# A change to a kernel

A Trainium2 kernel in raw Bass. Each change is traced through the code before it is run; then its result is given, and at the end why.

## The inputs

From the reference program:

~~~python
D_MODEL = 2048
BATCH = 1
SEQ = 256
DEPTH = 1
CHUNK = 64
EPS = 1e-6
ATTN_HEADS = 16
ATTN_KV_HEADS = 2
ATTN_HEAD_DIM = 64
ATTN_GROUP = ATTN_HEADS // ATTN_KV_HEADS
ATTN_WIDTH = ATTN_HEADS * ATTN_HEAD_DIM
ATTN_KV_WIDTH = ATTN_KV_HEADS * ATTN_HEAD_DIM
WINDOW = 128
WINDOW_CHUNKS = WINDOW // CHUNK
HG_WIDTH = D_MODEL - ATTN_WIDTH
HG_EXPAND = 128
HG_HEADS = HG_WIDTH // HG_EXPAND
HG_KEY_DIM = HG_EXPAND
HG_VAL_DIM = HG_WIDTH // HG_HEADS
HG_KEY_WIDTH = HG_HEADS * HG_KEY_DIM
D_MIX = ATTN_WIDTH + HG_WIDTH
D_FF = 5632
CONV_WIDTH = 3
SPLIT_SIZES = (ATTN_WIDTH, ATTN_KV_WIDTH, ATTN_KV_WIDTH, HG_KEY_WIDTH, HG_KEY_WIDTH, HG_WIDTH, HG_WIDTH)
SPLIT_POINTS = tuple(int(s) for s in np.cumsum(SPLIT_SIZES)[:-1])
D_IN_PROJ = int(sum(SPLIT_SIZES))
kernel_name = "hybrid_swa_hgrn2_convffn"
_drawn_inputs = setup_inputs
def setup_inputs(seed: int = 0) -> dict:
    key = jax.random.key(seed)
    ks = jax.random.split(key, 16)
    nrm = jax.random.normal
    return {
        "x": nrm(ks[0], (BATCH, SEQ, D_MODEL), jnp.float32),
        "attn_norm": 1.0 + 0.02 * nrm(ks[1], (DEPTH, D_MODEL), jnp.float32),
        "w_in": nrm(ks[2], (DEPTH, D_MODEL, D_IN_PROJ), jnp.float32) * D_MODEL ** -0.5,
        "q_norm": 1.0 + 0.02 * nrm(ks[3], (DEPTH, ATTN_HEAD_DIM), jnp.float32),
        "k_norm": 1.0 + 0.02 * nrm(ks[4], (DEPTH, ATTN_HEAD_DIM), jnp.float32),
        "attn_sinks": 0.5 * nrm(ks[5], (DEPTH, ATTN_HEADS), jnp.float32),
        "hg_lb_logits": 0.5 * nrm(ks[6], (DEPTH + 1, HG_KEY_WIDTH), jnp.float32),
        "hg_norm": 1.0 + 0.02 * nrm(ks[7], (DEPTH, HG_VAL_DIM), jnp.float32),
        "w_out": nrm(ks[8], (DEPTH, D_MIX, D_MODEL), jnp.float32) * D_MIX ** -0.5,
        "ffn_norm": 1.0 + 0.02 * nrm(ks[9], (DEPTH, D_MODEL), jnp.float32),
        "w_ffn_up": nrm(ks[10], (DEPTH, D_MODEL, 2 * D_FF), jnp.float32) * D_MODEL ** -0.5,
        "ffn_conv_w": nrm(ks[11], (DEPTH, CONV_WIDTH, 2 * D_FF), jnp.float32) * CONV_WIDTH ** -0.5,
        "ffn_conv_b": 0.01 * nrm(ks[12], (DEPTH, 2 * D_FF), jnp.float32),
        "w_ffn_down": nrm(ks[13], (DEPTH, D_FF, D_MODEL), jnp.float32) * D_FF ** -0.5,
    }
def setup_inputs(seed=0):
    import zlib
    import numpy as np
    out = dict(_drawn_inputs(seed))
    spreads = {}
    factors = {'attn_norm': 3.967,
     'q_norm': 8.0,
     'k_norm': 8.0,
     'attn_sinks': 8.0,
     'hg_norm': 6.236,
     'ffn_norm': 11.593,
     'ffn_conv_b': 24.499}
    for name, (base, spread) in spreads.items():
        noise = np.random.default_rng([zlib.crc32(name.encode()), seed]).standard_normal(out[name].shape)
        drawn = base * np.exp(spread * noise) if base else spread * noise
        out[name] = __import__('jax').numpy.asarray(drawn.astype(out[name].dtype))
    for name, factor in factors.items():
        out[name] = (out[name] * factor).astype(out[name].dtype)
    return out
~~~

## The kernel

This version passes the check below. Parts that the changes do not touch are left out, as marked.

~~~python
import concourse.bass as bass
from concourse import mybir
from contextlib import ExitStack
F32 = mybir.dt.float32
F32R = mybir.dt.float32r
I32 = mybir.dt.int32
ACT = mybir.ActivationFunctionType
ALU = mybir.AluOpType
AX = mybir.AxisListType.X
P = 128
D_MODEL, SEQ, CHUNK = 2048, 256, 64
EPS = 1e-6
# ... lines 13 to 18 left out
RING = 4
# ... lines 20 to 23 left out
GT = 512
Q_GROUPS = HEADS * HEAD_DIM // GC
# ... lines 26 to 38 left out
OUT_GROUPS = D_MODEL // GT
COLUMN_TILES = [slice(0, HALF), slice(HALF, P)]
NARROW_TILES = [slice(k, k + NARROW) for k in range(0, P, NARROW)]
CHUNKS = KT // 4
Q_F0 = 1 + Q_GROUPS
QUADS_OUT = KT // 8
Q_OUT = Q_F0 + 4 * PAIRS
Q_UP = Q_OUT + QUADS_OUT * OUT_GROUPS
# ... lines 47 to 59 stand in the diff
K_PAIR_AT = [[SEVEN_ORDER[SEVEN_AT[pair].index(at)] if at in SEVEN_AT[pair] else SEVENS + EIGHT_AT[pair].index(at)
              for at in range(QUADRUPLES)] for pair in range(COLUMN_PAIRS)]
ADDED_BEHIND = (23, "a")
MERGE_BEHIND = [(22, "a"), (43, "b")]
OLD_RING = 4
SLOTS = 4
SMALL_SLOT = SLOTS - 1
def slots_in_turn():
    slot_of, turn = [None] * OLD_RING, 0
    for kind in KINDS[OLD_RING:]:
        if kind in "CD":
            slot_of.append(SMALL_SLOT)
        else:
            slot_of.append(turn % SMALL_SLOT)
            turn += 1
# ... lines 75 to 81 stand in the diff
G_DOWN = G_UP + 2 * UP_GROUPS
KEYS = 2 * P
PENALTIES = 12
FAR = -1e34
ROW = P * 4
EXP_MAX = 2.0 ** 62
FORGET_MIN = 2.0 ** -63
def hybrid_layer(nc, x, attn_norm, w_in, q_norm, k_norm, sinks, lb_logits, hg_norm, w_out,
                 ffn_norm, w_up, conv_w, conv_b, w_down, out):
    ctx = ExitStack()
    with ctx:
        def sb(name, shape, dt=F32):
            return ctx.enter_context(nc.sbuf_tensor(name, shape, dt))
        def sem(name):
            return ctx.enter_context(nc.semaphore(name))
# ... lines 97 to 128 left out
        partial_of_p7 = nc.alloc_sbuf_tensor_at("partial_of_p7", [P, GT], F32, offset=consts_start)[:, :]
        assert consts_start + GT * 4 <= nc.sbuf_base
# ... lines 131 to 165 left out
        C = sb_at(place, "C", [P, 2, 2, SEQ])
# ... lines 167 to 216 left out
        sums_in_dram = nc.dram_tensor("s_parked", (P, PARKED_SUMS * 2 * 3 * P), F32)
        sums_in_dram_v = sums_in_dram.ap().rearrange("p (s n m) -> p s n m", n=2, m=3 * P)
        x2 = sb_at(list(small), "x2", [P, TT, 2 * GT])
        def sb_blocks(name, first, n, dt=F32):
            return sb_at([hs_region[0] + first * GT * 4, nc.sbuf_base], name, [P, n, GT], dt)
        def raw_and_lo(name, first, n):
            return sb_blocks(name, first, n), sb_blocks(name + "_lo", first, n, F32R)
        slots = [raw_and_lo("slot0", 0, 7), raw_and_lo("slot1", 7, 7), raw_and_lo("slot2", 32, 7)]
# ... lines 225 to 232 stand in the diff
        loaded = [sem(f"loaded{i}") for i in range(RING)]
        units_hi = sem("units_hi")
        units_split = sem("units_split")
        units_used = sem("units_used")
        groups_evacuated = sem("groups_evacuated")
        x_loaded = [sem(f"x_loaded{t}") for t in range(TT)]
# ... lines 239 to 279 left out
        o_made, o_squared, o_ln, o_rs = sem("o_made"), sem("o_squared"), sem("o_ln"), sem("o_rs")
        o_gated, o_turned, hg_hi, hg_lo = sem("o_gated"), sem("o_turned"), sem("hg_hi"), sem("hg_lo")
        u_cleared, tap2, tap1, tap0 = sem("u_cleared"), sem("tap2"), sem("tap1"), sem("tap0")
        silu_a, ab_made, gated_hi, gated_lo = (
            sem("silu_a"), sem("ab_made"), sem("gated_hi"), sem("gated_lo"))
        summed_step, s_made, s_rounded, s_split = (
            sem("summed_step"), sem("s_made"), sem("s_rounded"), sem("s_split"))
# ... lines 287 to 292 stand in the diff
        partial_copied, partial_step, q5_added, merged = (
            sem("partial_copied"), sem("partial_step"), sem("q5_added"), sem("merged"))
        banks_merged = sem("banks_merged")
        bank_done, out_added = sem("bank_done"), sem("out_added")
        stored = sem("stored")
        w_in_v = w_in.rearrange("(k p) n -> p k n", p=P)
        w_ig_v = w_in[:, COL_HI:COL_HG + HG_HEADS * HG_DIM].rearrange("(k p) (a n) -> p k a n", p=P, a=2)
# ... lines 300 to 312 left out
        banks_att = [high_banks if quad % 2 else low_banks for quad in range(Q_F0 + 1)]
# ... lines 314 to 322 left out
        IG_QUADS = [Q_F0 + 4 * j + c for j in range(PAIRS) for c in (2, 3)]
        OF_I, OF_G = slice(0, GC), slice(GC, 2 * GC)
        CROSS, WITHIN = slice(P, 2 * P), 2 * P
        def loads_until(quad):
            if isinstance(quad, int):
                return quad + 1 + sum(q <= quad for q in IG_QUADS)
            return quad + 1 + len(IG_QUADS)
        def level_columns(l):
            return l // 4, (l % 4) * P
        def q_of(pair, at):
            return pair * QUADRUPLES + at
        def is_seven(pair, at):
# ... lines 335 to 340 stand in the diff
            return Q_DOWN * RING + sum(len(pieces_of(n)) for n in range(q)) + "abc".index(piece)
        def last_piece_in(q, piece, same_place, blocks):
            last = []
            for n in range(*blocks(q, piece).indices(7)):
                users = [piece_number(m, p) for m in range(OLD_RING, q) if same_place(m) for p in pieces_of(m)
                         if n in range(*blocks(m, p).indices(7))]
# ... lines 347 to 349 left out
        def raw_piece_before(q, piece):
            return last_piece_in(q, piece, lambda m: SLOT_OF[m] == SLOT_OF[q], raw_blocks_of)
        def hi_piece_before(q, piece):
            return last_piece_in(q, piece, lambda m: m % HI_SLOTS == q % HI_SLOTS, blocks_of)
        LAST_OLD = piece_number(OLD_RING - 1, "b")
        def blocks_of(q, piece):
            if is_seven(*divmod(q, QUADRUPLES)):
                return {"a": slice(0, 2), "b": slice(2, 5), "c": slice(5, 7)}[piece]
            if KINDS[q] in "Dd":
                return {"a": slice(3, 5), "b": slice(5, 7)}[piece]
            return {"a": slice(0, 2), "b": slice(5, 7)}[piece]
        def raw_blocks_of(q, piece):
            if SLOT_OF[q] == SMALL_SLOT:
                return {"a": slice(0, 2), "b": slice(2, 4)}[piece]
            return blocks_of(q, piece)
        def slot_of(q, piece, as_lo):
            if SLOT_OF[q] == SMALL_SLOT:
                return slot3["ab".index(piece)][as_lo][:, :, :]
            return slots[SLOT_OF[q]][as_lo][:, blocks_of(q, piece), :]
        def raw_of(q, piece):
            return slot_of(q, piece, 0)
        def lo_slot(q, piece):
            return slot_of(q, piece, 1)
        def hi_slot(q, piece):
            return hi_slots[q % HI_SLOTS][:, blocks_of(q, piece), :]
        def in_large_slot(q):
            return KINDS[q] in "cd"
        def loaded_of(q, piece):
            return (four_loaded if in_large_slot(q) else down_loaded)[piece][SLOT_OF[q]]
        def down_loads(q):
            n = sum(is_seven(*divmod(m, QUADRUPLES)) + 1 for m in range(OLD_RING, q + 1)
                    if SLOT_OF[m] == SLOT_OF[q] and in_large_slot(m) == in_large_slot(q))
# ... lines 382 to 384 left out
        def wait_until_used(engine, number):
            engine.wait_ge(units_used, number + 1 + RING)
# ... lines 387 to 395 left out
        def bank_p7(pair):
            return sums_of[1 - pair][3]
        def out_columns(pair, b):
            return slice((2 * pair + b) * GT, (2 * pair + b + 1) * GT)
        def out_both(pair):
            return slice(2 * pair * GT, 2 * (pair + 1) * GT)
# ... lines 402 to 408 stand in the diff
        AS_MERGED = [(1, 0), (0, 0), (0, 1), (1, 1)]
        LAST_BANKS = [(b, t) for b in range(2) for t in range(TT)]
        def halves(ap, width):
            v = ap.rearrange("p (n two w) -> p n two w", two=2, w=width)
            return v[:, :, 0, :], v[:, :, 1, :]
        block = ctx.enter_context(nc.Block())
        @block.sync
        def _(sp):
            def load_unit(quad, i, view, row, rows_n, col, cols_n):
                sp.wait_ge(units_split, quad * RING + i + 1)
                sp.dma_start(raw[:, i, :].rearrange("p (k n) -> p k n", k=rows_n),
# ... lines 420 to 423 left out
            for t in range(TT):
                sp.dma_start(xt[:, t, :], x_v[:, t, :]).then_inc(x_loaded[t], 16)
            for half, loads in enumerate((half_loaded, loaded[0])):
                sp.dma_start(raw[:, 0, half * HALF_UNIT:(half + 1) * HALF_UNIT].rearrange("p (k n) -> p k n", k=2),
# ... lines 428 to 430 left out
            sp.dma_start(rows[LB:LB + 2 * HG_HEADS, 0, :], lb_logits.rearrange("l (h c) -> (l h) c", c=P))\
                .then_inc(small_loaded, 16)
            for i in range(2):
                c = slice(i * HEAD_DIM, (i + 1) * HEAD_DIM)
                sp.dma_start(rows[Q_GAIN:Q_GAIN + 1, 0, c], q_norm).then_inc(small_loaded, 16)
                sp.dma_start(rows[K_GAIN:K_GAIN + 1, 0, c], k_norm).then_inc(small_loaded, 16)
            sp.dma_start(rows[HG_GAIN:HG_GAIN + 1, 0, :], hg_norm).then_inc(small_loaded, 16)
            sp.dma_start(rows[0:N_CONV, 1, :], conv_b.rearrange("a (r c) -> (a r) c", c=P))\
                .then_inc(conv_loaded, 16)
            for tap in range(CONV):
                sp.dma_start(rows[0:N_CONV, 2 + tap, :],
                             conv_w[tap:tap + 1, :].rearrange("a (r c) -> (a r) c", c=P))\
                    .then_inc(conv_loaded, 16)
            sp.dma_start(sink[:, :], sinks.broadcast_to([P, HEADS])).then_inc(conv_loaded, 16)
            with sp.Fori(0, Q_GROUPS) as g:
                load_channels(g + 1, w_in_v, g * GC + COL_Q)
            def load_i_and_g(quad, j):
                for u in range(2 * RING):
                    q, i = quad + u // RING, u % RING
                    sp.wait_ge(units_split, q * RING + i + 1)
                    for k in range(2):
                        sp.dma_start(raw[:, i, k * GT:(k + 1) * GT].rearrange("p (a n) -> p a n", a=2),
                                     w_ig_v[:, 2 * u + k, :, bass.ds(j * GC, GC)]).then_inc(loaded[i], 16)
            load_channels(Q_F0, w_in_v, COL_HF)
            load_channels(Q_F0 + 1, w_in_v, COL_HQ)
            with sp.Fori(0, PAIRS - 1) as j:
                load_i_and_g(j * 4 + Q_F0 + 2, j)
                load_channels(j * 4 + Q_F0 + 4, w_in_v, j * GC + COL_HF + GC)
                load_channels(j * 4 + Q_F0 + 5, w_in_v, j * GC + COL_HQ + GC)
            load_i_and_g(Q_OUT - 2, PAIRS - 1)
            with sp.Fori(0, OUT_GROUPS) as n:
                for c in range(QUADS_OUT):
                    for i in range(RING):
                        load_unit(n * QUADS_OUT + Q_OUT + c, i, w_out_v, 8 * c + 2 * i, 2, n * GT, GT)
            with sp.Fori(0, UP_GROUPS) as g:
                load_channels(g * 2 + Q_UP, w_up_v, g * GC)
                load_channels(g * 2 + Q_UP + 1, w_up_v, g * GC + D_FF)
            def fetch_sums(pair):
                if pair == 0:
                    sp.wait_ge(gated_lo, UP_GROUPS)
                    sp.wait_ge(sum_parked, 16 * PARKED_SUMS)
                else:
                    sp.wait_ge(stored, 16)
                sp.dma_start(parked_sums[:, :, :, :, :].rearrange("p s n c m -> p (s n c m)").bitcast(F32),
                             sums_in_dram.ap()).then_inc(sums_back, 16)
            def fetch_x2(pair, part):
                if part == 0 and pair == 0:
                    sp.wait_ge(x2_parked, 16 * OUT_GROUPS)
                t, b = X2_PARTS[part]
                if part == X2_PARTS_APART:
                    wait_until_used(sp, piece_number(q_of(pair, SEVEN_AT[pair][LAST_PARKED_TURN]), "c"))
                sp.dma_start(x2[:, t, b * GT:(b + 1) * GT], parked_v[:, t, out_columns(pair, b)]).then_inc(x2_back, 16)
            def load_old(q):
                for r, piece in enumerate("ab"):
                    unit = piece_number(q, piece)
                    sp.wait_ge(units_split, unit + 1)
                    sp.dma_start(raw[:, unit % RING, :], w_down_v[:, 2 * K_PAIR_AT[0][q] + r, out_both(0)])\
                        .then_inc(loaded[unit % RING], 16)
            def wait_for_slot(q, piece):
                before = raw_piece_before(q, piece)
# ... lines 491 to 497 stand in the diff
                q, n = q_of(pair, at), K_PAIR_AT[pair][at]
                a_loaded, b_loaded = loaded_of(q, "a"), loaded_of(q, "b")
                wait_for_slot(q, "a")
                sp.dma_start(raw_of(q, "a")[:, 0, :], w_down_v[:, 2 * n, out_columns(pair, 1)]).then_inc(a_loaded, 16)
                sp.dma_start(raw_of(q, "a")[:, 1, :], u_sums_v[n, 1, :, pair, :]).then_inc(a_loaded, 16)
                wait_for_slot(q, "b")
# ... lines 504 to 509 stand in the diff
                    wait_for_slot(q, piece)
                    sp.dma_start(raw_of(q, piece).rearrange("p b m -> p (b m)"),
                                 w_down_v[:, 2 * K_PAIR_AT[pair][at] + r, out_both(pair)])\
                        .then_inc(loaded_of(q, piece), 16)
# ... lines 514 to 520 stand in the diff
                        continue
                    if is_seven(pair, at):
                        load_seven(pair, at)
                    else:
                        load_four(pair, at)
                    if at == SUMS_BACK_AT[pair]:
                        fetch_sums(pair)
                    for part in range(len(X2_PARTS)):
                        if at == X2_BACK_AT[pair][part]:
                            fetch_x2(pair, part)
        @block.gpsimd
        def _(pool):
            pool.sem_inc(units_split, RING)
            pool.sem_inc(units_used, RING)
# ... lines 535 to 567 left out
                                   ALU.mult).then_inc(penalties_made, 1)
            pool.wait_ge(dist_made, 4)
            for n in range(PENALTIES):
                make_penalty(n)
            pool.wait_ge(x_squared, 2 * TT)
            pool.memset(XK[:, :, :], 0.0).then_inc(xk_cleared, 1)
            for n in range(PENALTIES, HEADS):
# ... lines 575 to 593 stand in the diff
                .then_inc(gains_loaded, 16)
            act.dma_start(rows[KT:2 * KT, 0, :], ffn_norm.rearrange("a (r c) -> (a r) c", c=P))\
                .then_inc(second_gains_loaded, 16)
            act.preload_act_table_set("natural_log_exp_and_others")
            def make_hi(quad, i):
                act.wait_ge(loaded[i], loads_until(quad) * 16)
                act.wait_ge(units_used, quad * RING + i + 1)
                act.copy(w_hi[:, i, :], raw[:, i, :]).then_inc(units_hi, 1)
# ... lines 602 to 620 left out
            def first_hi(n):
                act.wait_ge(x_transposed, n + 1)
                high_parts_of_x(n, slice(P if n == 0 else 0, SEQ)).then_inc(h_hi, 1)
            def first_squares(t, half):
                c = slice(half * (D_MODEL // 2), (half + 1) * (D_MODEL // 2))
# ... lines 626 to 629 left out
            high_parts_of_x(0, slice(0, P)).then_inc(front_hi, 1)
            first_hi(0)
            act.wait_ge(loaded[0], loads_until(0) * 16)
            act.copy(w_hi[:, 0, HALF_UNIT:], raw[:, 0, HALF_UNIT:]).then_inc(units_hi, 1)
# ... lines 634 to 680 left out
            def copy_halves(quad, n, banks):
                act.wait_ge(units_used, (quad + 2) * RING)
                if n == 0:
                    act.wait_ge(k_normed, 1)
                elif n <= Q_GROUPS:
# ... lines 686 to 747 left out
            def q_slot(j, quad, attention_ends=False):
                sigmoid_exp(Q_F0 + 2 * j + 1, SG[:, :])
# ... lines 750 to 774 left out
            def i_slot(j, quad):
                sigmoid_exp(Q_F0 + 2 * j + 2, QE[:, :, :].rearrange("p a t -> p (a t)"))
# ... lines 777 to 791 left out
            def f_slot_of_next(j, quad, last=False):
                act.wait_ge(units_used, (quad + 1) * RING)
# ... lines 794 to 819 left out
            q_slot(0, Q_F0 + 1, attention_ends=True)
            for j in range(PAIRS - 1):
                i_slot(j, j * 4 + Q_F0 + 2)
                g_slot(j, j * 4 + Q_F0 + 3)
                f_slot_of_next(j, j * 4 + Q_F0 + 4)
                q_slot(j + 1, j * 4 + Q_F0 + 5)
# ... lines 826 to 829 left out
            def second_norm(n):
                act.wait_ge(groups_evacuated, G_OUT + n + 1 + BANK_PAIRS)
                c = slice(n * GT, (n + 1) * GT)
# ... lines 833 to 882 left out
            def hi_of_sums(g):
                blocks = C[:, 1, :, :].rearrange("p c (t m) -> p (c t) m", t=TT)
# ... lines 885 to 889 left out
                act.copy(gated[:, 2 * g, P:2 * P], blocks[:, 0, :])
                act.copy(s_tiles[g][0][:, :, :], blocks[:, 1:4, :]).then_inc(s_rounded, 1)
# ... lines 892 to 895 left out
            for g in range(SEVENS + 1):
# ... lines 897 to 900 left out
                if g < SEVENS:
                    hi_of_sums(g)
            with act.Fori(SEVENS + 1, UP_GROUPS - 1) as g:
# ... lines 904 to 908 left out
            def hi_of(pair, at):
                q = q_of(pair, at)
                for piece in pieces_of(q):
                    if piece == "c":
                        act.wait_ge(t4_made, seven_of(pair, at) + 1)
                    else:
                        wait_for_down(act, q, piece)
                    if q == OLD_RING:
                        act.wait_ge(units_split, {"a": LAST_OLD - 3, "b": LAST_OLD - 1, "c": LAST_OLD}[piece] + 1 + RING)
                    elif q == OLD_RING + 1:
                        act.wait_ge(units_split, LAST_OLD + 1 + RING)
                        wait_until_used(act, {"a": LAST_OLD - 3, "b": LAST_OLD - 2, "c": LAST_OLD - 1}[piece])
                    else:
                        wait_until_used(act, hi_piece_before(q, piece))
                    act.copy(hi_slot(q, piece), raw_of(q, piece)).then_inc(units_hi, 1)
                    if (q, piece) in MERGE_BEHIND:
                        copy_partial(MERGE_BEHIND.index((q, piece)))
            def copy_partial(pair):
                wait_until_used(act, piece_number(q_of(pair, SEVEN_AT[pair][-1]), "c"))
# ... lines 928 to 935 left out
            for n, (b, t) in enumerate(LAST_BANKS[:-1]):
                act.wait_ge(out_added, 4 + n + 1)
                act.dma_start(out_v[:, t, out_columns(1, b)], x2[:, t, b * GT:(b + 1) * GT]).then_inc(stored, 16)
            for n, half in enumerate((FIRST_HALF, SECOND_HALF)):
                c = out_columns(1, 1)
                act.wait_ge(out_added, 8 + n)
                act.dma_start(out_v[:, 1, c.start + half.start:c.start + half.stop],
                              x2[:, 1, GT + half.start:GT + half.stop]).then_inc(stored, 16)
            act.wait_ge(stored, 16 * (1 + len(LAST_BANKS) + 1))
        @block.vector
        def _(dve):
            def make_lo(quad, i):
                dve.wait_ge(units_hi, quad * RING + i + 1)
                dve.tensor_tensor(w_lo[:, i, :], raw[:, i, :], w_hi[:, i, :].bitcast(F32), ALU.subtract)\
                    .then_inc(units_split, 1)
            def evacuate(group, n, units, dst):
                dve.wait_ge(units_used, units + RING)
# ... lines 953 to 978 left out
            def first_lo(n):
                dve.wait_ge(h_hi, n + 1)
                low_parts_of_x(n, slice(P if n == 0 else 0, SEQ)).then_inc(h_lo, 1)
            def take(quad, src, dst):
                dve.wait_ge(units_used, (quad + 2) * RING)
# ... lines 984 to 1010 left out
            low_parts_of_x(0, slice(0, P)).then_inc(front_lo, 1)
# ... lines 1012 to 1014 left out
            dve.tensor_tensor(w_lo[:, 0, 0:HALF_UNIT], raw[:, 0, 0:HALF_UNIT], w_hi[:, 0, 0:HALF_UNIT].bitcast(F32),
                              ALU.subtract).then_inc(half_split, 1)
            first_lo(0)
            dve.wait_ge(units_hi, 1)
            dve.tensor_tensor(w_lo[:, 0, HALF_UNIT:], raw[:, 0, HALF_UNIT:], w_hi[:, 0, HALF_UNIT:].bitcast(F32),
                              ALU.subtract).then_inc(units_split, 1)
# ... lines 1021 to 1030 left out
            dve.tensor_scalar(later, far[first], float(CHUNK), None, ALU.add).then_inc(dist_made, 1)
# ... lines 1032 to 1043 left out
            dve.tensor_reduce(ss[:, :], ss_part[:, :, 0:2], AX, ALU.add).then_inc(q_eps_from, 1)
            dve.wait_ge(q_eps_from, 1)
            dve.tensor_scalar(q_eps[:, :], ss[:, :], EPS / D_MODEL, EPS * EPS, ALU.mult, ALU.add).then_inc(x_summed, 1)
# ... lines 1047 to 1054 left out
            dve.tensor_tensor(lb_t[:, 2, :], l1, lb_t[:, 0, :], ALU.subtract).then_inc(param_step, 1)
            make_lo(1, 2)
            dve.wait_ge(param_exp, 1)
            dve.tensor_tensor(lb_t[:, 3, :], lb_t[:, 1, :], lb_t[:, 2, :], ALU.add).then_inc(param_step, 1)
# ... lines 1059 to 1063 left out
            dve.tensor_scalar(one_lb[:, :], lb[:, :], -1.0, 1.0, ALU.mult, ALU.add).then_inc(params_made, 1)
# ... lines 1065 to 1082 left out
            def bias_and_max(g, pair):
# ... lines 1084 to 1086 left out
                for half in range(2):
# ... lines 1088 to 1091 left out
                    for t in range(TT):
                        k = slice(t * P, (t + 1) * P)
                        last = dve.scalar_tensor_tensor(PR[:, h, k],
                                                        bank_s[half][:, pair * KEYS + t * P:pair * KEYS + (t + 1) * P],
                                                        q_scale[:, pair, t, half:half + 1],
                                                        penalty[:, n % PENALTIES, k], ALU.mult, ALU.add)
# ... lines 1098 to 1108 left out
            def scale_p(g, pair):
# ... lines 1110 to 1112 left out
                dve.tensor_tensor(d, d, exp_sink[:, g % 2, :, 2 * pair:2 * pair + 2], ALU.add)\
# ... lines 1114 to 1121 left out
            def att_mix_lo(g):
                dve.wait_ge(att_hi, g + 1)
                dve.tensor_tensor(mix[:, 2 * g:2 * g + 2, SEQ:2 * SEQ],
                                  banks_o_att[g][:, :].rearrange("p (a t) -> p a t", a=2),
                                  mix[:, 2 * g:2 * g + 2, 0:SEQ].bitcast(F32), ALU.subtract)\
# ... lines 1127 to 1144 left out
            def hg_mix_lo(j):
                dve.wait_ge(hg_hi, j + 1)
                rows_of = slice(2 * j + KT // 2, 2 * j + 2 + KT // 2)
                dve.scalar_tensor_tensor(mix[:, rows_of, SEQ:2 * SEQ],
                                         bank_o[:, :].rearrange("p (a t) -> p a t", a=2),
                                         cols[:, HG_GAIN:HG_GAIN + 1], mix[:, rows_of, 0:SEQ].bitcast(F32),
                                         ALU.mult, ALU.subtract).then_inc(hg_lo, 1)
# ... lines 1152 to 1154 left out
            def left_exponents(l):
# ... lines 1156 to 1158 left out
                return dve.tensor_tensor(E[:, l, 0, :].rearrange("p (n w) -> p n w", w=w), r, b_left,
                                         ALU.subtract)
            def right_exponents(l):
# ... lines 1162 to 1164 left out
                return dve.tensor_tensor(E[:, l, 1, :].rearrange("p (n w) -> p n w", w=w), b_right, r,
                                         ALU.subtract)
# ... lines 1167 to 1177 left out
            def q_slot(j, quad, attention_ends=False):
# ... lines 1179 to 1184 left out
                dve.tensor_scalar(K[:, :, :].rearrange("p a t -> p (a t)"), fe, -1.0, 1.0,
                                  ALU.mult, ALU.add).then_inc(k_made, 1)
# ... lines 1187 to 1193 left out
                dve.tensor_tensor_scan(B[:, :], tile_start[:, :], LF[:, :], 0.0, ALU.mult, ALU.add)\
# ... lines 1195 to 1207 left out
                dve.tensor_tensor(centre, in_blocks[:, :, 1:2], in_blocks[:, :, 2:3], ALU.add)\
# ... lines 1209 to 1214 left out
                dve.scalar_tensor_tensor(QB[:, :].rearrange("p (n w) -> p n w", w=BLOCK), in_blocks, 2.0,
                                         centre.broadcast_to([P, 2 * SEQ // BLOCK, BLOCK]),
                                         ALU.mult, ALU.subtract).then_inc(exponents_made, 1)
# ... lines 1218 to 1294 left out
            q_slot(0, Q_F0 + 1, attention_ends=True)
            for j in range(PAIRS - 1):
                i_slot(j, j * 4 + Q_F0 + 2)
                g_slot(j, j * 4 + Q_F0 + 3)
                f_slot_of_next(j, j * 4 + Q_F0 + 4)
                q_slot(j + 1, j * 4 + Q_F0 + 5)
# ... lines 1301 to 1304 left out
            def add_to_x(group, units, n):
                dve.wait_ge(units_used, units + RING)
                c = bass.ds(n * GT, GT)
                for t in range(TT):
                    last = dve.tensor_tensor(xt[:, t, c], xt[:, t, c], pair_of(group)[t][:, :], ALU.add)
# ... lines 1310 to 1328 left out
            dve.tensor_reduce(ss[:, :], ss_part[:, :, :], AX, ALU.add).then_inc(x_summed, 1)
# ... lines 1330 to 1332 left out
            def taps(n, ab, g, quad):
# ... lines 1334 to 1336 left out
                for tap, before, after in ((1, tap2, tap1), (0, tap1, tap0)):
                    for c in range(2):
                        col = g * 2 + ab * (N_CONV // 2) + c + conv_col(tap)
                        dve.wait_ge(before, n * 2 + c + 1)
                        dve.scalar_tensor_tensor(C[:, ab, c, :], U[:, c, tap:tap + SEQ],
                                                 cols[:, bass.ds(col, 1)], C[:, ab, c, :],
                                                 ALU.mult, ALU.add).then_inc(after, 1)
# ... lines 1344 to 1348 left out
            def b_work(g, quad, sums_too=False):
# ... lines 1350 to 1357 left out
                dve.tensor_tensor(gated[:, bass.ds(g * 2, 2), SEQ:2 * SEQ], C[:, 1, :, :],
                                  gated[:, bass.ds(g * 2, 2), 0:SEQ].bitcast(F32), ALU.subtract)\
# ... lines 1360 to 1363 left out
            def sums_of_activations(g):
                blocks = C[:, 1, :, :].rearrange("p c (t m) -> p (c t) m", t=TT)
                a11, a21, a12, a22 = [blocks[:, n, :] for n in range(4)]
                dve.wait_ge(gated_lo, g + 1)
                dve.tensor_tensor(a22, a21, a22, ALU.subtract).then_inc(summed_step, 1)
                dve.wait_ge(summed_step, 3 * g + 1)
                dve.tensor_tensor(a21, a11, a21, ALU.subtract).then_inc(summed_step, 1)
                dve.wait_ge(summed_step, 3 * g + 2)
                dve.tensor_tensor(a11, a22, a11, ALU.subtract).then_inc(summed_step, 1)
                dve.wait_ge(summed_step, 3 * g + 3)
                dve.tensor_tensor(a12, a11, a12, ALU.add).then_inc(s_made, 1)
            def lo_of_sums(g):
                blocks = C[:, 1, :, :].rearrange("p c (t m) -> p (c t) m", t=TT)
                dve.wait_ge(s_rounded, g + 1)
                dve.tensor_tensor(gated[:, 2 * g, SEQ + P:2 * SEQ], blocks[:, 0, :],
                                  gated[:, 2 * g, P:2 * P].bitcast(F32), ALU.subtract)
                dve.tensor_tensor(s_tiles[g][1][:, :, :], blocks[:, 1:4, :],
                                  s_tiles[g][0][:, :, :].bitcast(F32), ALU.subtract).then_inc(s_split, 1)
            for g in range(SEVENS):
# ... lines 1383 to 1385 left out
            with dve.Fori(SEVENS, UP_GROUPS - 1) as g:
# ... lines 1387 to 1390 left out
            c0, c1 = slice(0, GT), slice(GT, 2 * GT)
            def free_the_banks(pair):
                wait_until_used(dve, piece_number(q_of(pair, SEVEN_AT[pair][-1]), "c"))
                dve.wait_ge(x2_back, 16 * 4 * (pair + 1))
                dve.tensor_tensor(x2[:, 0, c0], x2[:, 0, c0], bank_q5(pair)[:, :], ALU.add)
                dve.tensor_tensor(x2[:, 1, c0], x2[:, 1, c0], bank_q5(pair)[:, :], ALU.add).then_inc(banks_merged, 1)
                dve.wait_ge(partial_copied, pair + 1)
                dve.tensor_tensor(x2[:, 0, c1], x2[:, 0, c1], bank_p1(pair)[:, :], ALU.add).then_inc(banks_merged, 1)
                dve.tensor_tensor(partial, partial, bank_p6(pair)[:, :], ALU.add).then_inc(banks_merged, 1)
                dve.wait_ge(banks_merged, 4 * pair + 3)
                dve.tensor_tensor(partial_of_p7, partial, bank_p7(pair)[:, :], ALU.add).then_inc(banks_merged, 1)
            def rest_of_merge(pair):
                dve.wait_ge(banks_merged, 4 * pair + 4)
                dve.tensor_tensor(x2[:, 0, c0], x2[:, 0, c0], partial, ALU.subtract)
                dve.tensor_tensor(x2[:, 1, c1], x2[:, 1, c1], partial_of_p7, ALU.add)
                dve.tensor_tensor(x2[:, 1, c0], x2[:, 1, c0], partial_of_p7, ALU.subtract).then_inc(merged, 1)
            def split(q, piece):
                dve.wait_ge(units_hi, piece_number(q, piece) + 1)
                dve.tensor_tensor(lo_slot(q, piece), raw_of(q, piece), hi_slot(q, piece).bitcast(F32),
                                  ALU.subtract).then_inc(units_split, 1)
            def sums_of_weights(pair, at):
                q, s = q_of(pair, at), seven_of(pair, at)
# ... lines 1413 to 1432 stand in the diff
                    if (q, piece) in MERGE_BEHIND:
                        free_the_banks(MERGE_BEHIND.index((q, piece)))
            def add_last(pair):
                dve.wait_ge(merged, pair + 1)
                for n, (b, t) in enumerate(LAST_BANKS):
                    c = slice(b * GT, (b + 1) * GT)
                    if n < len(LAST_BANKS) - 1 or pair == 1:
                        dve.wait_ge(bank_done, pair * (len(LAST_BANKS) - 1) + n + 1)
                    else:
                        wait_until_used(dve, piece_number(q_of(pair, QUADRUPLES - 1), "b"))
                    dve.tensor_tensor(x2[:, t, c], x2[:, t, c], bank_c(pair, t, b)[:, :], ALU.add)\
                        .then_inc(out_added, 1)
            for pair in range(COLUMN_PAIRS):
                for at in range(QUADRUPLES):
                    if q_of(pair, at) >= OLD_RING:
# ... lines 1448 to 1452 left out
            wait_until_used(dve, piece_number(q_of(1, QUADRUPLES - 1), "b"))
            dve.wait_ge(out_added, 8)
            second = slice(GT + GT // 2, 2 * GT)
            dve.tensor_tensor(x2[:, 1, second], x2[:, 1, second], last_half(1), ALU.add).then_inc(out_added, 1)
        @block.tensor
        def _(pe):
            def transpose(dst, src, n=P):
                return pe.transpose(dst, src, ident[0:n, 0:n])
            def keep_busy(times, c=slice(0, P)):
                for _ in range(times):
                    pe.matmul(bank[7][:, c], all_mean[:, :], all_mean[:, :], start=True, stop=True)
            def turn_x(n, t):
# ... lines 1465 to 1469 left out
                elif n == 0:
# ... lines 1471 to 1480 left out
            def high(i, banks, first, final):
                for k in range(4):
                    for b in range(2):
                        c = slice(k * GC + b * P, k * GC + (b + 1) * P)
# ... lines 1485 to 1487 left out
            def low(i, banks):
                for k in range(4):
                    for b in range(2):
                        c = slice(k * GC + b * P, k * GC + (b + 1) * P)
# ... lines 1492 to 1494 left out
            def unit_channels(quad, i, banks, in_the_middle=None):
                pe.wait_ge(units_split, quad * RING + i + 1 + RING)
# ... lines 1497 to 1499 left out
                else:
                    low(i, banks)
                    if in_the_middle is not None:
                        in_the_middle()
                    last = high(i, banks, False, i == RING - 1)
                last.then_inc(units_used, 1)
            def quad_channels(quad, banks):
                for i in (0, 1):
                    pe.wait_ge(units_split, quad * RING + i + 1 + RING)
                    high(i, banks, i == 0, False)
                for i in (0, 1):
                    low(i, banks).then_inc(units_used, 1)
                for i in (2, 3):
                    pe.wait_ge(units_split, quad * RING + i + 1 + RING)
                    low(i, banks)
                for i in (2, 3):
                    high(i, banks, False, i == RING - 1).then_inc(units_used, 1)
            def unit_tokens(quad, i, group, src, k0, k_all):
                pe.wait_ge(units_split, quad * RING + i + 1 + RING)
                banks = pair_of(group)
                for t in range(TT):
                    for k in range(2):
                        hi, lo = w_hi[:, i, k * GT:(k + 1) * GT], w_lo[:, i, k * GT:(k + 1) * GT]
# ... lines 1523 to 1527 left out
                last.then_inc(units_used, 1)
# ... lines 1529 to 1537 left out
            keep_busy(3, slice(P, 2 * P))
# ... lines 1539 to 1542 left out
            HIGH, LOW = slice(0, SEQ), slice(SEQ, 2 * SEQ)
            def first_products(i, tiles, weights, x_part, last_of_all=False):
                for k in tiles:
                    tile = RING * i + k
                    for b in range(2):
                        at = k * GC + b * P
                        last = pe.matmul(bank[0][:, b * SEQ:(b + 1) * SEQ], weights[:, i, at:at + P],
                                         hs[:, tile, x_part],
                                         start=(tile == 0 and b == 0 and weights is w_hi and x_part is HIGH),
                                         stop=(last_of_all and tile == KT - 1), skip_group_check=True)
                return last
            def first_of_all():
# ... lines 1555 to 1561 left out
                pe.wait_ge(units_hi, 1)
                pe.wait_ge(h_hi, 2)
                first_products(0, (2, 3), w_hi, HIGH)
                pe.wait_ge(units_split, 1 + RING)
                first_products(0, (2, 3), w_lo, HIGH)
                pe.wait_ge(h_lo, 2)
                first_products(0, (2, 3), w_hi, LOW).then_inc(units_used, 1)
            def first_unit(i):
                pe.wait_ge(units_hi, i + 1)
# ... lines 1571 to 1576 left out
                pe.wait_ge(units_split, i + 1 + RING)
                first_products(i, (0, 1, 2, 3), w_lo, HIGH)
                pe.wait_ge(h_lo, 2 * i + 2)
                first_products(i, (2, 3), w_hi, LOW, True).then_inc(units_used, 1)
# ... lines 1581 to 1613 left out
            def scores(g):
# ... lines 1615 to 1619 left out
                rows_of = [slice(half * HEAD_DIM, (half + 1) * HEAD_DIM) for half in range(2)]
                for pair in range(2):
                    for t in range(TT):
                        at = pair * KEYS + t * P
                        for half in range(2):
                            r = rows_of[half]
                            for c in range(2):
                                queries = slice(t * P + c * CHUNK, t * P + (c + 1) * CHUNK)
# ... lines 1628 to 1653 left out
            def times_v(g):
# ... lines 1655 to 1658 left out
                c = slice(kv * HEAD_DIM, (kv + 1) * HEAD_DIM)
# ... lines 1660 to 1663 left out
                for part in range(2):
                    q = slice(part * CHUNK, (part + 1) * CHUNK)
# ... lines 1666 to 1689 left out
            def unit_i_and_g(quad, i, j, u):
                pe.wait_ge(units_split, quad * RING + i + 1 + RING)
                for t in range(TT):
                    for k in range(2):
                        hi, lo = w_hi[:, i, k * GT:(k + 1) * GT], w_lo[:, i, k * GT:(k + 1) * GT]
# ... lines 1695 to 1700 left out
                last.then_inc(units_used, 1)
# ... lines 1702 to 1707 left out
            def i_slot(j, quad):
                pe.wait_ge(w_in_taken, Q_F0 + 2 * j + 1)
                for i in range(RING):
                    unit_i_and_g(quad, i, j, i)
            def head_scores():
                for h in range(2):
                    tile = slice(h * P, (h + 1) * P)
# ... lines 1715 to 1724 left out
                for l in reversed(range(NL - 1)):
                    b, at_l = level_columns(l)
                    for h in range(2):
                        for t in range(TT):
                            token, right = h * SEQ + t * P, (h * TT + t) * HALF
                            at = at_l + t * HALF
                            for s in COLUMN_TILES if 2 * LEVELS[l] > NARROW else NARROW_TILES:
                                q = slice(s.start // 2, s.stop // 2)
# ... lines 1733 to 1770 left out
            def f_slot_of_next(j, quad):
                pe.wait_ge(w_in_taken, Q_F0 + 2 * j + 2)
# ... lines 1773 to 1776 left out
            pe.wait_ge(w_in_taken, Q_F0)
# ... lines 1778 to 1833 left out
            def four(pair, at):
                q = q_of(pair, at)
                for r, piece in enumerate("ab"):
                    pe.wait_ge(units_split, piece_number(q, piece) + 1 + RING)
# ... lines 1838 to 1845 left out
                    last.then_inc(units_used, 1)
            def last_by_banks(pair):
                at = QUADRUPLES - 1
                q = q_of(pair, at)
                def add(n, r, c=slice(0, GT), dst=None, start=False):
                    b, t = LAST_BANKS[n]
                    piece = "ab"[r]
                    pe.wait_ge(units_split, piece_number(q, piece) + 1 + RING)
# ... lines 1854 to 1857 left out
                for n in range(len(LAST_BANKS) - 1):
                    add(n, 0)
                    add(n, 1).then_inc(bank_done, 1)
                add(3, 0, FIRST_HALF)
                add(3, 1, FIRST_HALF).then_inc(bank_done, 1)
                pe.wait_ge(banks_merged, 4 * (pair + 1))
                add(3, 0, SECOND_HALF, last_half(pair), True)
                add(3, 1, SECOND_HALF, last_half(pair)).then_inc(units_used, 2)
            def seven(pair, at):
# ... lines 1867 to 1876 left out
                pe.wait_ge(units_split, piece_number(q, "a") + 1 + RING)
                three(bank_p1(pair), *of_gated(2 * n, 0), *hi_and_lo(q, "a", 0), first, final)
                three(bank_p7(pair), *sum_3, *hi_and_lo(q, "a", 1), first, final).then_inc(units_used, 1)
                pe.wait_ge(units_split, piece_number(q, "b") + 1 + RING)
                three(bank_c(pair, 0, 0), *minus_sum_4, *hi_and_lo(q, "b", 0), False, False)
                three(bank_c(pair, 0, 1), *of_gated(2 * n + 1, 0), *hi_and_lo(q, "b", 1), False, False)
                three(bank_q5(pair), *sum_1, *hi_and_lo(q, "b", 2), first, final).then_inc(units_used, 1)
                pe.wait_ge(units_split, piece_number(q, "c") + 1 + RING)
                three(bank_p6(pair), *sum_2, *hi_and_lo(q, "c", 0), first, final)
                three(bank_c(pair, 1, 1), *of_gated(2 * n + 1, 1), *hi_and_lo(q, "c", 1), False, False)\
                    .then_inc(units_used, 1)
            for pair in range(COLUMN_PAIRS):
                for at in range(QUADRUPLES):
                    if pair == 0 and at == SEVEN_AT[0][0]:
                        pe.wait_ge(groups_evacuated, G_DOWN + BANK_PAIRS)
                        pe.wait_ge(s_split, SEVENS)
# ... lines 1893 to 1923 left out
~~~

## The check

Each version is built for the chip and then run in the instruction-level simulator with its race detector on. The run must end, and the outputs must be finite and agree with the reference within bounds. A version can fail by a data race, a semaphore race, a deadlock, NaN or inf, wrong values, a read of memory that it has not written, or a refusal by the build. The simulator fills memory that was never written with NaN and refuses most reads of bytes that still belong to an earlier tile. The race detector takes semaphore waits and drains, with what follows from them, as order. Queue order serves between TensorE's matmuls and transposes, except in the row-tile case below; on another engine it does not order a compute instruction's write after an earlier compute instruction's read, whatever the distance. It also counts as data races, when nothing orders them, two engines on one PSUM bank and 32-partition quadrant, reads included; two matmuls from different row tiles of one tiling mode into one bank and quadrant; and two Pool instructions in which different Q7 cores both read or both write the same 16 partitions, the cores being counted from each operand's start partition. A wait on an engine's compute instruction covers its earlier compute instructions. Most reads of SBUF or PSUM bytes last written under another tensor's name are refused, padding included.

## Change 1, to the kernel above

~~~diff
--- before.py
+++ after.py
@@ -47,13 +47,14 @@
 Q_DOWN = Q_UP + 2 * UP_GROUPS
 QUADRUPLES = KT_FF // 2
 COLUMN_PAIRS = OUT_GROUPS // 2
-PATTERNS = ["CCCCSSSSSDSSSSSDSSSSSc", "CcSSDSSSSSDSSSSSDSSSCc"]
+PATTERNS = ["CCCCSSSSSSSSDSSSSSSSSc", "CcSSSDSSSSSSSDSSSSSSCc"]
 KINDS = "".join(PATTERNS)
 SEVENS = PATTERNS[0].count("S")
 SEVEN_AT = [[at for at, kind in enumerate(pattern) if kind == "S"] for pattern in PATTERNS]
 EIGHT_AT = [[at for at, kind in enumerate(pattern) if kind != "S"] for pattern in PATTERNS]
 RESIDENT_SUMS = 14
 PARKED_SUMS = SEVENS - RESIDENT_SUMS
+SECOND_SUM_IN_DRAM = (2, 4, 6, 8, 10, 12)
 LAST_PARKED_TURN = 6
 FIRST_PARKED_TURN = LAST_PARKED_TURN - PARKED_SUMS + 1
 SEVEN_ORDER = [*range(FIRST_PARKED_TURN), *range(RESIDENT_SUMS, SEVENS), *range(FIRST_PARKED_TURN, RESIDENT_SUMS)]
@@ -75,7 +76,8 @@
     return slot_of
 SLOT_OF = slots_in_turn()
 HI_SLOTS = 2
-SUM_STEP = (13, 3)
+FIRST_SUM_QUAD = Q_F0
+SUM_STEP = (7, 2)
 SCRATCH = 1024
 G_OUT = 0
 G_UP = G_OUT + OUT_GROUPS
@@ -225,8 +227,8 @@
         slot3 = [raw_and_lo("slot3a", 14, 2), raw_and_lo("slot3b", 30, 2)]
         hi_slots = [sb_blocks("hi_slot0", 16, 7, F32R), sb_blocks("hi_slot1", 23, 7, F32R)]
         partial = sb_blocks("partial", 39, 1)[:, 0, :]
-        u_sums = nc.dram_tensor("u_sums", (SEVENS * 2 * P, 2 * GT), F32)
-        u_sums_v = u_sums.ap().rearrange("(n j p) (c m) -> n j p c m", j=2, p=P, m=GT)
+        u_sums = nc.dram_tensor("u_sums", (SEVENS * 3 * P, 2 * GT), F32)
+        u_sums_v = u_sums.ap().rearrange("(n j p) (c m) -> n j p c m", j=3, p=P, m=GT)
         parked = nc.dram_tensor("x2_parked", (SEQ, D_MODEL), F32)
         parked_v = parked.ap().rearrange("(t p) n -> p t n", p=P)
         bank = [ctx.enter_context(nc.psum_tensor(f"bank{i}", [P, 512], F32)) for i in range(8)]
@@ -287,6 +289,7 @@
         sum_parked, sums_back = sem("sum_parked"), sem("sums_back")
         x2_parked, x2_back = sem("x2_parked"), sem("x2_back")
         down_loaded = {piece: [sem(f"down_loaded_{piece}{n}") for n in range(SLOTS)] for piece in "ab"}
+        second_sum_loaded = [sem(f"second_sum_loaded{n}") for n in range(SMALL_SLOT)]
         four_loaded = {piece: [sem(f"four_loaded_{piece}{n}") for n in range(SMALL_SLOT)] for piece in "ab"}
         t2_made, t4_made = sem("t2_made"), sem("t4_made")
         sums_copied, sums_added = sem("sums_copied"), sem("sums_added")
@@ -335,6 +338,14 @@
             return PATTERNS[pair][at] == "S"
         def seven_of(pair, at):
             return pair * SEVENS + SEVEN_AT[pair].index(at)
+        def second_sum_in_dram(q):
+            pair, at = divmod(q, QUADRUPLES)
+            return is_seven(pair, at) and K_PAIR_AT[pair][at] in SECOND_SUM_IN_DRAM
+        def second_sums_loaded(q):
+            n = sum(second_sum_in_dram(m) and SLOT_OF[m] == SLOT_OF[q] for m in range(OLD_RING, q + 1))
+            return 16 * n
+        def second_sums_made(q):
+            return sum(is_seven(*divmod(m, QUADRUPLES)) and not second_sum_in_dram(m) for m in range(q + 1))
         def pieces_of(q):
             return "abc" if is_seven(*divmod(q, QUADRUPLES)) else "ab"
         def piece_number(q, piece):
@@ -402,7 +413,7 @@
         X2_PARTS = [(1, 1), (1, 0), (0, 0), (0, 1)]
         X2_PARTS_APART = 2 - (PARKED_SUMS - 1)
         SUMS_BACK_AT = [5, 7]
-        X2_BACK_AT = [[5, 5, 17, 17], [13, 13, 19, 19]]
+        X2_BACK_AT = [[5, 17, 17, 17], [13, 19, 19, 19]]
         FIRST_HALF, SECOND_HALF = slice(0, GT // 2), slice(GT // 2, GT)
         def last_half(pair):
             return bank_q5(pair)[:, FIRST_HALF]
@@ -491,7 +502,7 @@
                 if before is not None:
                     wait_until_used(sp, before)
                 elif SLOT_OF[q] == 2:
-                    wait_until_used(sp, LAST_OLD - 3 if piece == "a" else LAST_OLD - 1)
+                    wait_until_used(sp, LAST_OLD - {"a": 3, "b": 1, "c": 0}[piece])
                 elif SLOT_OF[q] == SMALL_SLOT and piece == "b":
                     wait_until_used(sp, LAST_OLD)
             def load_seven(pair, at):
@@ -504,6 +515,10 @@
                 sp.dma_start(raw_of(q, "b")[:, 0:2, :].rearrange("p b m -> p (b m)"),
                              w_down_v[:, 2 * n + 1, out_both(pair)]).then_inc(b_loaded, 16)
                 sp.dma_start(raw_of(q, "b")[:, 2, :], u_sums_v[n, 0, :, pair, :]).then_inc(b_loaded, 16)
+                if second_sum_in_dram(q):
+                    wait_for_slot(q, "c")
+                    sp.dma_start(raw_of(q, "c")[:, 0, :], u_sums_v[n, 2, :, pair, :])\
+                        .then_inc(second_sum_loaded[SLOT_OF[q]], 16)
             def load_four(pair, at):
                 q = q_of(pair, at)
                 for r, piece in enumerate("ab"):
@@ -514,7 +529,7 @@
             for q in range(OLD_RING):
                 load_old(q)
             wait_until_used(sp, Q_DOWN * RING - 1)
-            sp.wait_ge(sums_added, 16 * 2 * SEVENS)
+            sp.wait_ge(sums_added, 16 * (2 * SEVENS + len(SECOND_SUM_IN_DRAM)))
             for pair in range(COLUMN_PAIRS):
                 for at in range(QUADRUPLES):
                     if q_of(pair, at) < OLD_RING:
@@ -575,19 +590,31 @@
                 pool.wait_ge(biased, n - PENALTIES + 1)
                 make_penalty(n)
             def wait_for_step(step):
-                pool.wait_ge(units_used, (Q_F0 + 3) * RING + step * SUM_STEP[0] // SUM_STEP[1] + RING)
+                pool.wait_ge(units_used, FIRST_SUM_QUAD * RING + step * SUM_STEP[0] // SUM_STEP[1] + RING)
             def column_block(tile, c):
                 return w_down_v[:, tile, :].rearrange("p (pair c m) -> p pair c m", c=2, m=GT)[:, :, c, :]
+            step, copied, added = 0, 0, 0
             for n in range(SEVENS):
-                wait_for_step(4 * n)
+                wait_for_step(step)
                 pool.dma_start(u_sums_v[n, 0], column_block(2 * n, 1)).then_inc(sums_copied, 16)
-                wait_for_step(4 * n + 1)
+                wait_for_step(step + 1)
                 pool.dma_start(u_sums_v[n, 1], column_block(2 * n + 1, 0)).then_inc(sums_copied, 16)
-                wait_for_step(4 * n + 2)
-                pool.wait_ge(sums_copied, 16 * 2 * (n + 1))
+                step, copied = step + 2, copied + 2
+                if n in SECOND_SUM_IN_DRAM:
+                    wait_for_step(step)
+                    pool.dma_start(u_sums_v[n, 2], column_block(2 * n + 1, 0)).then_inc(sums_copied, 16)
+                    step, copied = step + 1, copied + 1
+                wait_for_step(step)
+                pool.wait_ge(sums_copied, 16 * copied)
                 for j in range(2):
-                    wait_for_step(4 * n + 2 + j)
+                    wait_for_step(step + j)
                     pool.dma_start(u_sums_v[n, j], column_block(2 * n, 0), accum_op=ALU.add).then_inc(sums_added, 16)
+                step, added = step + 2, added + 2
+                if n in SECOND_SUM_IN_DRAM:
+                    wait_for_step(step)
+                    pool.wait_ge(sums_added, 16 * added)
+                    pool.dma_start(u_sums_v[n, 2], u_sums_v[n, 0], accum_op=ALU.add, max_dma_last_dim=2 * GT * 4).then_inc(sums_added, 16)
+                    step, added = step + 1, added + 1
         @block.scalar
         def _(act):
             act.dma_start(rows[0:KT, 0, :], attn_norm.rearrange("a (r c) -> (a r) c", c=P))\
@@ -1413,20 +1440,32 @@
                 b21, b22, t1 = [raw_of(q, "b")[:, m, :] for m in range(3)]
                 t2, t4 = [raw_of(q, "c")[:, m, :] for m in range(2)]
                 wait_for_down(dve, q, "b")
-                before = raw_piece_before(q, "c")
-                if before is not None:
-                    wait_until_used(dve, before)
-                elif SLOT_OF[q] == 2:
-                    wait_until_used(dve, LAST_OLD)
-                dve.tensor_tensor(t2, t1, b21, ALU.add).then_inc(t2_made, 1)
-                dve.wait_ge(t2_made, s + 1)
+                if second_sum_in_dram(q):
+                    dve.wait_ge(second_sum_loaded[SLOT_OF[q]], second_sums_loaded(q))
+                else:
+                    before = raw_piece_before(q, "c")
+                    if before is not None:
+                        wait_until_used(dve, before)
+                    elif SLOT_OF[q] == 2:
+                        wait_until_used(dve, LAST_OLD)
+                    dve.tensor_tensor(t2, t1, b21, ALU.add).then_inc(t2_made, 1)
+                    dve.wait_ge(t2_made, second_sums_made(q))
                 dve.tensor_tensor(t4, t2, b22, ALU.add).then_inc(t4_made, 1)
+            def split_both(q):
+                dve.wait_ge(units_hi, piece_number(q, "c") + 1)
+                blocks = slice(blocks_of(q, "b").start, blocks_of(q, "c").stop)
+                raw_b_and_c, lo_b_and_c = [slots[SLOT_OF[q]][as_lo][:, blocks, :] for as_lo in range(2)]
+                dve.tensor_tensor(lo_b_and_c, raw_b_and_c, hi_slots[q % HI_SLOTS][:, blocks, :].bitcast(F32),
+                                  ALU.subtract).then_inc(units_split, 2)
             def lo_of(pair, at):
                 q = q_of(pair, at)
+                if is_seven(pair, at):
+                    sums_of_weights(pair, at)
+                    split(q, "a")
+                    dve.wait_ge(t4_made, seven_of(pair, at) + 1)
+                    split_both(q)
+                    return
                 for piece in pieces_of(q):
-                    if piece == "b" and is_seven(pair, at):
-                        sums_of_weights(pair, at)
-                        dve.wait_ge(t4_made, seven_of(pair, at) + 1)
                     split(q, piece)
                     if (q, piece) == ADDED_BEHIND:
                         add_last(0)
~~~

### Trace

1. Hunks in diff order.
- Patterns: `PATTERNS` rewritten; `SECOND_SUM_IN_DRAM` added. Alters `SEVENS`, `PARKED_SUMS`, `SLOT_OF`, `K_PAIR_AT`.
- `FIRST_SUM_QUAD`, `SUM_STEP`: pacing of the Pool DMAs.
- `u_sums` grows from two to three DRAM planes per n.
- `second_sum_loaded`: three new semaphores.
- Helpers `second_sum_in_dram`, `second_sums_loaded`, `second_sums_made`.
- `X2_BACK_AT`: three parts move to 17 and 19.
- `wait_for_slot`: a "c" case for slot 2.
- `load_seven`: a DMA into block 5 of the large slot.
- `sums_added` total raised.
- Pool loop: extra copy and accumulate of plane 2.
- DVE: `sums_of_weights` conditional, new `split_both`, `lo_of` reordered.

2. Pattern counts. The first is 4+8+1+8+1 = 22 with 16 S; the second is 2+3+1+7+1+6+2 = 22 with 16 S. `SEVENS` = 16 and `PARKED_SUMS` = 2. `FIRST_PARKED_TURN` = 5, so `SEVEN_ORDER` = 0..4, 14, 15, 5..13, which is 16 entries. The six non-sevens get 16..21. Every pair index appears once.

3. Slots. From q=4 the sevens take 0,1,2,0,1,2,0,1; q12 (D) takes 3; q13..20 take 2,0,1,2,0,1,2,0; q21 (c) takes 1; q22 takes 3; q23 takes 2; q24..26 take 0,1,2; q27 takes 3; q28..34 take 0,1,2,0,1,2,0; q35 takes 3; q36..41 take 1,2,0,1,2,0; q42 takes 3; q43 takes 1. `raw_piece_before` is computed from these, so it follows the new assignment.

4. Do the hooks still fall on code that runs them? `ADDED_BEHIND` is (23,"a"), kind c; `MERGE_BEHIND` is q22 (C) and q43 (c). All three are non-sevens, so the new early `return` for sevens skips none of them.

5. Parked sums and x2. A parked sum has 2*3*128 = 768 floats, two make 1536 of the 2048 in x2. `X2_PARTS_APART` = 2-(2-1) = 1, so part 0, (1,1), is floats 1536..2047 and may arrive early. Part 1 waits for "c" of turn 6: at 10 in pair 0, at 9 in pair 1. It is now fetched at 17 and 19, and parts 2 and 3 follow on the same issuing engine after that wait. `fetch_sums` is at 5 before turn 5 (at 9), and at 7 before turn 5 (at 8). The allocation of `parked_sums` and the parking code are left out, so the overlap is not confirmed by a printed line.

6. Could those fetches deadlock? `free_the_banks(0)` needs `x2_back` 64, all issued by at 17, and turn 15 (at 20) used. The wait at 17 needs only q10. For pair 1, q29's `stored` needs `add_last(0)` behind q23, whose loads precede q29. No cycle in the printed waits.

7. Pool pacing. Q_GROUPS is 4 with GC of 256, so Q_F0 = 5 and Q_DOWN = 73 with the hidden constants implied by the shapes. Steps number 16*4+6*2 = 76. The last waits for 20+75*7//2+4 = 286 on `units_used`. SP's `wait_until_used(sp, Q_DOWN * RING - 1)` asks for 296 before it asks for the sums, so Pool finishes without needing SP's down loads.

8. Pool DMA order. At n=0: two copies, wait `sums_copied` 32, two accumulates. At n=2: copied = 4+3 = 7, wait 112, then two adds make added = 6 and the wait is 96 before plane 2 reads plane 0. Each wait covers every DMA issued so far on that semaphore. The Trainium skill's DMA page says that only the full count means landed and that an accumulate must wait for the earlier DMA; both are met. The final total is 32+6 = 38, and SP waits 16*(2*16+6) = 608: equal. Plane 2 is b21 plus t1, the old t2.

9. Is the accumulate legal? It is DRAM to DRAM from `pool`, fp32 to fp32, the engine where accumulation is allowed. `max_dma_last_dim=2 * GT * 4` is 4096. Whether this counts bytes (one 1024-float row) or elements is not printed; the same page gives 2048 elements as a CCE maximum. That leaves doubt, but no refusal follows from the printed lines.

10. The "c" load. Stored sums occur at q6, 8, 13, 15, 17, 19, then 26, 29, 33, 36, 38, 40. q6 is slot 2's first user: `before` is None and the new entry `"c": 0` waits for `LAST_OLD`, as the DVE branch does. q8 in slot 1 waits for q5's "c". q4 and q5 have indices 0 and 1, hence no stored sum.

11. Does t4 in block 6 overwrite bytes still in use, now that DVE skips `wait_until_used`? `wait_for_slot(q, "c")` covers blocks 5..7, the DMA starts after it, and DVE waits `second_sum_loaded` at the full count. Order reaches block 6 through SP and the DMA.

12. Semaphore counts. For slot 2, q6 waits 16 and q13 waits 32. The second DMA is issued only after PE used q6, which is after DVE met 16, so the two completions cannot mix. `down_loads` still counts two a and two b loads for a seven; the third load has its own semaphore. `t2_made` now counts non-stored sevens: q4 gives 1, q5 2, q7 3, matching `second_sums_made`.

13. For its source, Act's copy of "c" waits only for `t4_made`. That increment follows DVE's wait on `second_sum_loaded`, so block 5 has landed; block 6 was written by that DVE instruction. Both bytes carry the raw slot name.

14. `split_both` on q6: blocks 2..7, shape [128,5,512] for raw, lo and hi alike. It waits `units_hi` for "c", which covers Act's earlier b copy. DVE's own earlier reads of b21, b22, t1, t2 must precede the in-place lo write: `dve.wait_ge(t4_made, seven_of(pair, at) + 1)` stands in front. It adds 2 to `units_split`, and three per seven remains right; an engine increment of 2 already stands in `last_by_banks`.

15. q's b load needs at the latest q-3 used; Act's q copies need at the latest q-2 used (for q4 and q5 also old splits); neither needs q's own a split. For q6, `LAST_OLD` needs only old splits. No cycle.

16. Forecast. Values stay algebraically equal, with one more Winograd pair per column pair. The riskiest new access is t4's write of block 6 without its own use wait; `wait_for_slot(q, "c")` with `second_sum_loaded` closes it. What remains are the unprinted parking lines and the meaning of the DMA row limit. A pass is expected.

Verdict before the run: it passes the check (chance of passing: 79 in 100).

### Result

The version passed the check. It also gave the right result on a Trainium2 chip.

## Why change 1 passed

A near version deadlocked:

~~~text
DeadlockException: Deadlock detected!
simulate(): machine quiescent with 43 timeline(s) still parked — deadlock:
  core 0 I-1104: parked on SemWait { wait: SyncWait { sync_type: semaphore, id: 106, ant_name: Some("units_used"), wait_mode: sem_ge_imm, wait_value: Some(308), wait_reg: None }, receive_overhead_ns: 8 }
  core 0 I-2804: parked on SemWait { wait: SyncWait { sync_type: semaphore, id: 217, ant_name: Some("down_loaded_a0"), wait_mode: sem_ge_imm, wait_value: Some(32), wait_reg: None }, receive_overhead_ns: 4 }
[cut]
~~~

From that version to this one:

~~~diff
--- before.py
+++ after.py
@@ -78,5 +78,5 @@
 HI_SLOTS = 2
 FIRST_SUM_QUAD = Q_F0
-SUM_STEP = (4, 1)
+SUM_STEP = (7, 2)
 SCRATCH = 1024
 G_OUT = 0
~~~

The easiest place to break is the Pool pacing: `wait_for_step` makes Pool wait on `units_used`, which PE advances, while SP holds back every new down load until `sums_added` reaches its full count.

Recounted, Q_F0 = 5 and Q_DOWN = 73, with hidden constants inferred from shapes. Units before the down phase number 292. The four old quadruples add 8 without needing sums, so with the initial RING the count stops at 304 until new loads arrive.

`SUM_STEP = (7, 2)` keeps the last step, 75, at 20 + 262 + 4 = 286. That also lies under the 296 SP awaits before asking for the sums.

The near version's `SUM_STEP = (4, 1)` asks 20 + 4·71 + 4 = 308 at step 71, the second accumulate of n = 14. This is exactly the value of the parked wait, I-1104, and on the printed lines the one line that differs enters only Pool's `wait_for_step`. I-2804 waits for `down_loaded_a0` at 32, likely the scalar engine on q4, the first user of slot 0, whose two "a" loads SP has not issued. So Pool waits for units that need SP, and SP waits for Pool.

The deciding rule comes from the code and the message: a pacing wait must stay within the count reachable without the paced work.

The trace in hindsight. The forecast was right. Step 7 decided it: it computed the last wait, 286, and set it below SP's 296, the margin that the near version breaks by waiting for 308 when 304 is the ceiling. Step 1 is false in one point: in `X2_BACK_AT` one part per column pair moves, from 5 to 17 and from 13 to 19, not three; three parts per pair stand at 17 and 19 after the move. The forecast did not rest on that count, and step 5 has the move right. Step 16 named the t4 write as the riskiest access, whereas the near version's run points to the pacing of step 7. Step 9 left the meaning of `max_dma_last_dim` open; the passing build, simulator run and chip run settle that this call is accepted and gives right results. Step 5 rested on the left-out `parked_sums` allocation and parking code; the pass agrees with it, without showing those lines. Step 7 also used inferred constants, which the message's 308 bears out.

To carry over. When background DMAs are paced by a progress semaphore and a later phase waits for them all, compute the last pacing threshold and compare it with the highest count reachable before that phase's wait is released.
